# A change to a kernel

A Trainium2 kernel in raw Bass. Each change is traced through the code before it is run; then its result is given, and at the end why.

## The inputs

From the reference program:

~~~python
D_MODEL = 1024
BATCH = 1
SEQ = 256
DEPTH = 1
M_HEADS = 4
M_HEAD_DIM = 128
M_WIDTH = M_HEADS * M_HEAD_DIM
M_CONV = 4
M_CHUNK = 64
A_HEADS = 8
A_HEAD_DIM = 64
A_WIDTH = A_HEADS * A_HEAD_DIM
MOBA_BLOCK = 256
MOBA_TOPK = 3
Q_BLOCK = 64
ROPE_THETA = 10000.0
D_FF = ((8 * D_MODEL + 3 * 256 - 1) // (3 * 256)) * 256
N_MOD = 6
IN_SPLITS = (M_WIDTH, M_WIDTH, M_WIDTH, M_WIDTH, M_HEADS, M_HEADS, A_WIDTH, A_WIDTH, A_WIDTH, D_MODEL, D_MODEL)
D_IN = 4 * M_WIDTH + 2 * M_HEADS + 3 * A_WIDTH + 2 * D_MODEL
F_GATE_OFFSET = 4 * M_WIDTH + M_HEADS
RMS_EPS = 1e-6
DEPTH_2 = 2
N_MEM = 256
EPS = 1e-6
A_WIDTH_2 = 512
CONV_WIDTH = 3
POOL_WINDOWS = (2, 4, 8, 16)
POOL_GROUP = 128
B_WIDTH = 512
C_HEADS = 8
C_LATENT = 128
C_HEAD_DIM = 64
IDX_HEADS = 8
IDX_DIM = 64
DSA_TOPK_MAX = 256
Q_BLOCK_2 = 128
REL_BUCKETS = 32
REL_MAX_DIST = 128
D_HEADS = 4
D_KEY = 128
D_VAL = 128
CHUNK = 64
X_HEADS = 4
X_HEAD_DIM = 256
N_KEYS = 128
N_EXPERTS = 16384
PEER_HEADS = 8
PEER_TOPK = 16
def setup_inputs(seed=0):
    out = dict(first_inputs(seed))
    for name, value in second_inputs(seed + 1).items():
        if name != "x":
            out[name + "_2"] = value
    return out
def setup_inputs(seed=0):
    import zlib
    import numpy as np
    out = dict(_drawn_inputs(seed))
    spreads = {}
    factors = {'norm1_g': 7.333,
     'norm2_g': 4.44,
     'conv_b': 8.0,
     'm_norm_g': 7.896,
     'even_pool_scale_2': 3.864,
     'odd_kv_norm_2': 8.0,
     'odd_hg_norm_2': 8.0,
     'mem_norm_2': 8.0,
     'xattn_norm_2': 8.0,
     'peer_norm_2': 5.382,
     'final_norm_2': 2.826}
    for name, (base, spread) in spreads.items():
        noise = np.random.default_rng([zlib.crc32(name.encode()), seed]).standard_normal(out[name].shape)
        drawn = base * np.exp(spread * noise) if base else spread * noise
        out[name] = jnp.asarray(drawn.astype(out[name].dtype))
    for name, factor in factors.items():
        out[name] = (out[name] * factor).astype(out[name].dtype)
    return out
~~~

## The kernel

This version passes the check below. Parts that the changes do not touch are left out, as marked.

~~~python
from contextlib import ExitStack
import numpy as np
import concourse.bass as bass
from concourse import mybir
ALU = mybir.AluOpType
ACT = mybir.ActivationFunctionType
AXX = mybir.AxisListType.X
F32 = mybir.dt.float32
U32 = mybir.dt.uint32
I32 = mybir.dt.int32
F32R = mybir.dt.float32r
P = 128
S = 256
NT = S // P
# ... lines 15 to 24 left out
CH, CR, CDH = 8, 128, 64
# ... lines 26 to 28 left out
HH, HK = 4, 128
XH, XDH = 4, 256
PH, NK, PK = 8, 128, 16
SEL = PH * PK
LEVELS = [128, 64, 32, 16, 8, 4, 2, 1]
PARTS = 4
PW = 4096 // PARTS
RAW_RING, SPLIT_RING = 6, 3
RING = 8
GROUP = 2
# ... lines 39 to 44 stand in the diff
NCOL = sum(w for _, w in COLS.values())
CONST = {}
for _n, _w in (("ident", P), ("flip", P), ("ones", P), ("causal", 2 * S), ("tri", P), ("freq", 32), ("iota", 16)):
    CONST[_n] = (sum(w for _, w in CONST.values()), _w)
NCONST = sum(w for _, w in CONST.values())
SMALL = {}
for _n, _w in (("gates", KD * 8), ("pool_w", 4 * P), ("w_uv", CH * CDH)):
    SMALL[_n] = (sum(w for _, w in SMALL.values()), _w)
NSMALL = sum(w for _, w in SMALL.values())
# ... lines 54 to 57 left out
NMASK = 2 + (len(LEVELS) - 1) * 2
class Plan:
# ... lines 60 to 63 left out
    def add(self, stage, n=1, taker="vector", marks=None, hold=False):
# ... lines 65 to 84 left out
    def mark(self, stage, i=0):
        return self.fills[self.first[stage][0] + i][0]
    def bank(self, stage, i=0):
        return self.banks[self.first[stage][0] + i]
    def before(self, stage, i=0):
# ... lines 90 to 98 left out
def units_of(plan, name, n, between={}):
# ... lines 100 to 215 left out
def build(nc, io):
    plan = make_plan()
# ... lines 218 to 222 left out
    with ExitStack() as ctx:
        def sb(name, shape, dt=F32):
            return ctx.enter_context(nc.sbuf_tensor(name, shape, dt))
        def sem(name):
            return ctx.enter_context(nc.semaphore(name))
        X = sb("X", [P, NT, D])
# ... lines 229 to 239 left out
        small = sb("small", [P, NSMALL])
# ... lines 241 to 246 left out
        def area(at, *shape):
            n = int(np.prod(shape))
            v = arena[:, at:at + n]
            if len(shape) == 1:
                return v
            names = "abc"[:len(shape)]
            return v.rearrange(f"p ({' '.join(names)}) -> p {' '.join(names)}", **dict(zip(names[1:], shape[1:])))
        def stat(at, *shape):
            n = int(np.prod(shape))
            v = st[:, at:at + n]
            if len(shape) == 1:
                return v
            names = "abc"[:len(shape)]
            return v.rearrange(f"p ({' '.join(names)}) -> p {' '.join(names)}", **dict(zip(names[1:], shape[1:])))
        def named_cols(t, table, name):
            a, n = table[name]
            return t[:, a:a + n]
# ... lines 264 to 266 left out
        freq, iota = named_cols(const, CONST, "freq"), named_cols(const, CONST, "iota")
# ... lines 268 to 294 left out
        p_g = area(3072, NT, SEL)
        p_half, p_tanh, p_w = (area(3328 + SEL * i, SEL) for i in range(3))
# ... lines 297 to 299 left out
        rows = [rows_a[:, i, :] for i in range(3)] + [rows_b[:, i, :] for i in range(3)] + [rows_c[:, i, :] for i in range(2)]
        diag = area(23168, DIAGS, P)
        p_act = area(24192, SEL)
# ... lines 303 to 326 stand in the diff
        h_K0 = area(4496, HH, P)
        h_i = area(5008, NT, 512)
        lb_row = area(6032, 2, 512)
        h_row = area(7056, 512)
# ... lines 331 to 340 stand in the diff
        h_tmp = area(13840, HH, P)
        h_kT = area(14352, HH, P)
        h_g = area(14864, 512)
        yd = area(14864, 512)
        h_x = area(15376, HH, P)
        h_sc = area(15888, HH, P)
# ... lines 347 to 353 stand in the diff
        onehot = arena[0:BUCKETS, 22048:22560]
        rb_sb = arena[0:8, 22560:23072]
        c_rep = gain[:, 0, :].rearrange("p (k n) -> p k n", k=KD)
        x_kT1 = sb("x_kT1", [P, 8, S])
        x_kTs, x_vs = [area(12928, 8, S), x_kT1], [area(14976, NT, D), area(0, NT, D)]
        mem_in = area(15368, NT, D)
        pe_filled = sem("pe_filled")
# ... lines 361 to 365 left out
        def S_(name):
            if name not in named:
                named[name] = sem(name)
            return named[name]
        class Steps:
# ... lines 371 to 377 left out
            def overlap(self, ins):
                n = self.count[id(self.own)] = self.count.get(id(self.own), 0) + 1
                ins.then_inc(self.own, 1)
                if n > 1:
                    self.eng.wait_ge(self.own, n - 1)
            def all(self):
                self.eng.wait_ge(self.own, self.count[id(self.own)])
            def free(self, ins, stage, i=0, wait=True):
                who, n = plan.took(stage, i)
                assert who == self.name
                ins.then_inc(took[who], 1)
                if wait:
                    self.eng.wait_ge(took[who], n)
        def filled(eng, stage, i=0):
            eng.wait_ge(pe_filled, plan.mark(stage, i))
            return banks[:, plan.bank(stage, i), :]
        def after(eng, stage, i=0):
            who, n = plan.took(stage, i)
            eng.wait_ge(took[who], n)
# ... lines 397 to 418 left out
        def row_of(c, j):
            n = c * SEL + j
# ... lines 421 to 426 left out
        norms_by_chain = [(c, n) for c, (l, _) in enumerate(CHAINS) for n in ((7, 8, 9) if l else (5, 6))]
# ... lines 428 to 431 left out
        def _(sp):
            def row(dst, name, at=0, n=None):
                a, w = ROWS[name]
                n = n or w
                return sp.dma_start(dst, io["rows"][0:1, a + at:a + at + n].to_broadcast([P, n]))
            def next_gain(m, read):
                sp.wait_ge(S_("h_ready"), read)
                n, slot = gain_loads[m]
                row(gain[:, slot, :], "norm", n * D, D).then_inc(S_(f"late_gain_in{slot}"), 16)
# ... lines 441 to 447 stand in the diff
                    sp.wait_ge(pe_filled, plan.mark("e_out", 3))
                    load_keys(0)
                elif (stage, i) == ("x_k1", 1):
# ... lines 451 to 457 stand in the diff
                    load_masks(2)
                elif stage == "o_ik.3":
                    load_masks(3)
                elif stage == "o_hq.2":
                    next_gain(2, norms_at(2, 7))
                elif stage == "o_hf.3":
                    next_gain(4, norms_at(2, 9))
                elif i == 0 and stage in ("o_ql.2", "o_ql.3"):
                    c = int(stage[-1])
                    sp.wait_ge(S_("scratch_written"), 16)
                    sp.wait_ge(S_("hscores_ready"), c - 1)
                    src = bass.AP(tensor=bias_scratch.tensor, offset=P * (1 - c % 2), ap=[[1, P], [2 * S, 8], [1, S]])
                    sp.dma_start(hankel.rearrange("p (h s) -> p h s", h=8), src).then_inc(S_("hankel_in"), 16)
                elif i == 0 and stage in ("x_o.2", "x_o.3"):
                    c = int(stage[-1])
                    sp.wait_ge(pe_filled, plan.mark(f"o{c}_s3"))
# ... lines 474 to 478 left out
                elif i == 0 and stage == "o_out.3":
                    next_gain(5, norms_at(3, 7))
            sp.dma_start(X[:], io["x"].rearrange("b (t p) d -> p (b t) d", p=P)).then_inc(S_("x_in"), 16)
            sp.dma_start(const[:], io["const"]).then_inc(S_("const_in"), 16)
            for m in range(PARTS * len(tiles)):
                if m >= RAW_RING:
                    n, part = divmod(m - RAW_RING, PARTS)
                    if n in split:
                        sp.wait_ge(S_("lo_made"), parts_before(n) + part + 1)
                    else:
                        wait_used(sp, n, part)
# ... lines 490 to 495 left out
            for t in range(NT):
                sp.wait_ge(S_("final_ready"), t + 1)
                sp.dma_start(out[:, t, :], H[:, t, :]).then_inc(S_("out_written"), 16)
            sp.wait_ge(S_("out_written"), 16 * NT)
        @block.gpsimd
        def _(po):
# ... lines 502 to 507 left out
            po.dma_start(pos_i[:], io["pos"]).then_inc(S_("pos_in"), 16)
            po.wait_ge(S_("ada_summed"), 3 * PARTS)
            po.dma_start(small[:], io["small"]).then_inc(S_("small_in"), 16)
# ... lines 511 to 517 left out
            def low(stage, i=None):
                first = tile_no[stage]
                count = sum(st == stage for st, _ in tiles) if i is None else 1
                for n in range(first + (i or 0), first + (i or 0) + count):
                    assert parts_before(n) == lows[0]
                    for part in range(PARTS):
# ... lines 524 to 526 left out
                        po.tensor_tensor(W_lo[:, slot, :], W[:, (PARTS * n + part) % RAW_RING, :],
                                         W_hi[:, slot, :].bitcast(F32), ALU.subtract).then_inc(S_("lo_made"), 1)
# ... lines 529 to 535 left out
            po.wait_ge(pe_filled, plan.mark("ada11"))
# ... lines 537 to 540 left out
            po.wait_ge(pe_filled, plan.mark("merge", 15))
# ... lines 542 to 550 left out
            po.wait_ge(pe_filled, plan.mark("down", 3))
# ... lines 552 to 558 left out
            for c, (l, t) in enumerate(CHAINS):
                for j in range(SEL):
                    n, slot, turn = row_of(c, j)
                    if j % (2 * PK) == 0:
                        po.wait_ge(S_("eid_ready"), c * (PH // 2) + j // (2 * PK) + 1)
# ... lines 564 to 569 left out
        def _(pe):
# ... lines 571 to 843 left out
            natural("e_out", 2)
            def odd(c, t):
                kt = t + 1
                turn_norm(c, 7, t)
                dense(f"o_ik.{c}", 0, [(slice(0, P + 8), slice(0, P + 8), False), (cols_at(S, P), cols_at(P + 8, P), True)])
# ... lines 849 to 854 left out
                turn(f"o_kT.{c}", [h_kn[:, b * P:(b + 1) * P] for b in range(HH)])
# ... lines 856 to 858 left out
                def decays(n):
                    bank = claim(f"h_d{n}.{c}")
                    m = h_mask[:, 2 * n if n else t, :]
                    for hd in range(HH):
                        mm = pe.matmul(bank[:, hd * P:(hd + 1) * P], h_f[:, hd * P:(hd + 1) * P], m, start=True, stop=True)
                    mm.then_inc(pe_filled, 1)
                decays(0)
                for n in range(len(LEVELS)):
                    if n + 1 < len(LEVELS):
                        decays(n + 1)
                    feed()
                    if n == 0 and t == 0:
                        continue
                    pe.wait_ge(S_("level_ready"), len(LEVELS) * (c - 2) + n + 1)
# ... lines 873 to 879 stand in the diff
                for hd in range(HH):
                    mm = pe.matmul(bank[:, hd * P:(hd + 1) * P], h_kT[:, hd, :], h_qT[:, hd, :], start=True, stop=True)
                mm.then_inc(pe_filled, 1)
# ... lines 883 to 885 left out
                for hd in range(HH):
                    d = slice(hd * P, (hd + 1) * P)
                    mm = pe.matmul(bank[:, d], h_sc[:, hd, :], h_i[:, t, d], start=True, stop=t == 0)
                    if t:
                        mm = pe.matmul(bank[:, d], h_x[:, hd, :], h_i[:, 0, d], start=False, stop=True)
# ... lines 891 to 904 left out
                def score(u):
                    bank = claim(f"o{c}_s{u}")
                    for h in range(2):
                        hd = 2 * u + h
                        out = bank[:, h * S:h * S + kt * P]
                        pe.matmul(out, o_qT[:, hd, :], o_cT[:, 0:kt * P], start=True, stop=False)
# ... lines 911 to 1034 left out
        def _(act):
# ... lines 1036 to 1054 left out
            def high_S(src, b):
                act.activation(HT_hi[:, b:b + src.shape[1], :], src, ACT.Copy).then_inc(S_("hT_hi"), 1)
# ... lines 1057 to 1061 left out
            def attend(name, units, scale, PT, n_keys, base, sums):
                def probabilities(u):
                    p, t = units[u]
                    act.wait_ge(S_("smax_ready"), base + u + 1)
                    for h in range(2):
                        hd = 2 * p + h
                        step(act.activation(probs[:, u % 2, h * S:(h + 1) * S], scrA[:, u % 2, h * S:(h + 1) * S], ACT.Exp,
                                            bias=stat(612 + 2 * (u % 2) + h, 1), scale=scale,
                                            accum_out=sums[:, t, hd:hd + 1]), "probs_ready" if h else None)
# ... lines 1071 to 1075 left out
            def leave(name, u, p, t, PT, n_keys):
# ... lines 1077 to 1079 left out
                step.free(act.activation(PT[:, 2 * p:2 * p + 2, 0:kt, t * P:(t + 1) * P], src, ACT.Copy),
                          f"{name}_t{u}")
            at = [None, 0]
            def row_weights(g):
                c = at[0]
                e = slice(g * GROUP, (g + 1) * GROUP)
# ... lines 1086 to 1090 left out
                for j in range(g * GROUP, (g + 1) * GROUP):
                    n = row_of(c, j)[0]
                    if n >= DIAGS:
# ... lines 1094 to 1099 stand in the diff
                        row_weights(at[1])
                        at[1] += 1
            def drain():
# ... lines 1103 to 1105 left out
            def take(out, stage, i=0, cut=None, scale=None):
                bank = filled(act, stage, i)
                src = bank if cut is None else bank[:, cut]
                if len(out.shape) == 3:
                    src = src.rearrange("p (a b) -> p a b", a=out.shape[1])
                ins = act.activation(out, src, ACT.Copy) if scale is None else act.activation(out, src, ACT.Copy, scale=scale)
                step.free(ins, stage, i)
# ... lines 1113 to 1115 left out
            def squares(t):
                step(act.activation(H[:, t, :], X[:, t, :], ACT.Square, accum_out=stat(604, 1)), "squares_ready")
# ... lines 1118 to 1122 left out
            step.free(act.activation(stat(448, 2 * KD), filled(act, "ada")[:, 0:2 * KD], ACT.Copy), "ada")
            for i in range(4):
                after(act, "T0", i)
                t, g = i // 2, i % 2
                p = (slice(None), slice(4 * g, 4 * g + 4), slice(t * P, (t + 1) * P))
# ... lines 1128 to 1190 left out
            for i in range(6):
                act.wait_ge(pe_filled, plan.mark(f"ff_u{NF // 2 - 1}") if i < 2 else plan.first["down"][1] + i - 1)
# ... lines 1193 to 1200 left out
            for b in range(2):
                act.wait_ge(pe_filled, plan.first["down"][1] + 5 + b)
# ... lines 1203 to 1218 left out
            act.wait_ge(pe_filled, plan.mark("e_z", 7))
# ... lines 1220 to 1222 left out
            high("e_out", 2)
            high("e_out", i=1)
            def odd(c, t):
                kt = t + 1
                after(act, f"p_v{t}", 1)
                squares(t)
# ... lines 1229 to 1231 left out
                take(o_c[:, t, :], f"o_ik.{c}", cut=slice(0, P + 8))
# ... lines 1233 to 1235 left out
                if c == 2:
                    act.wait_ge(S_("lb_diff"), 1)
                    step(act.activation(lb_row[:, 0, :], lb_row[:, 0, :], ACT.Exp))
                    step(act.activation(lb_row[:, 1, :], lb_row[:, 1, :], ACT.Exp), "lb_exp")
                step.free(act.activation(h_f, filled(act, f"o_hf.{c}"), ACT.Sigmoid), f"o_hf.{c}")
# ... lines 1241 to 1243 left out
                take(o_cT[:, t * P:(t + 1) * P], f"o_cT.{c}", cut=slice(0, P))
# ... lines 1245 to 1247 left out
                take(h_kT, f"o_kT.{c}")
                act.wait_ge(S_("forget_ready"), c - 1)
                step(act.activation(h_f, h_f, ACT.Ln), "hlog_ready")
                feed()
                take(h_qT, f"o_hq.{c}")
# ... lines 1253 to 1261 stand in the diff
                        take(h_x, f"h_s0.{c}")
                    if n + 1 < len(LEVELS):
                        decay(n + 1)
# ... lines 1265 to 1269 left out
                for u in range(4):
# ... lines 1271 to 1275 left out
                    step.free(act.activation(dst, src, ACT.Relu, scale=IDH ** -0.5), f"idx.{c}", u)
# ... lines 1277 to 1280 left out
                def probabilities(u):
                    act.wait_ge(S_("o_max_ready"), 4 * (c - 2) + u + 1)
                    for h in range(2):
                        w = slice(h * S, h * S + kt * P)
                        step(act.activation(o_probs[u % 2][:, w], o_scr[:, u % 2, w], ACT.Exp,
# ... lines 1286 to 1290 left out
                for u in range(4):
                    bank = filled(act, f"o{c}_t{u}")
                    src = bank.rearrange("p (h s t) -> p h s t", h=2, s=NT)[:, :, 0:kt, :]
                    step.free(act.activation(o_PT[:, 2 * u:2 * u + 2, 0:kt, :], src, ACT.Copy), f"o{c}_t{u}")
# ... lines 1295 to 1302 left out
                take_turned(f"o_yT.{c}")
                feed()
                feed(4)
# ... lines 1306 to 1314 stand in the diff
                for i in range(2):
                    feed()
                    take(x_qT[l][:, 4 * i:4 * i + 4, :], f"x_q.{c}", i)
                    feed()
                for p in range(2):
                    act.wait_ge(S_("x_max_ready"), 2 * c + p + 1)
                    bank = filled(act, f"x_s.{c}", p)
                    for h in range(2):
                        w = slice(h * S, (h + 1) * S)
                        ins = act.activation(x_probs[l][:, p, w], bank[:, w], ACT.Exp, bias=stat(612 + 2 * p + h, 1),
                                             scale=XDH ** -0.5, accum_out=stat(272 + 2 * p + h, 1))
                        if h:
                            step.free(ins, f"x_s.{c}", p)
# ... lines 1328 to 1330 left out
                for p in range(2):
                    bank = filled(act, f"x_t.{c}", p)
                    src = bank.rearrange("p (h s t) -> p h s t", h=2, s=NT)
                    step.free(act.activation(x_PT[l][:, 2 * p:2 * p + 2, :, :], src, ACT.Copy), f"x_t.{c}", p)
# ... lines 1335 to 1337 left out
                feed(4)
            def queries(c, l, t):
                after(act, f"x_o.{c}", 1)
# ... lines 1341 to 1346 stand in the diff
                    take(p_qT[l], f"p_q{n}.{c}")
                    feed()
# ... lines 1349 to 1354 stand in the diff
                    for j in range(2):
                        i = 2 * n + j
                        bank = filled(act, "x_k1", i).rearrange("p (b t) -> p b t", b=2)
                        step.free(act.activation(x_kT1[:, 2 * i:2 * i + 2, :], bank, ACT.Copy), "x_k1", i)
                feed(8)
                act.wait_ge(pe_filled, plan.mark("x_v1", 3))
# ... lines 1361 to 1363 left out
            for c, (l, t) in enumerate(CHAINS):
                if c:
                    at[:] = [c - 1, 0]
                if l:
                    odd(c, t)
                cross(c, l, t)
# ... lines 1370 to 1377 stand in the diff
            after(act, "p_v2", 1)
            squares(0)
            drain()
            after(act, "p_v3", 1)
            squares(1)
        @block.vector
        def _(v):
            step = Steps(v, "vector_step", "vector")
            def tt(out, a, b, op, signal=None):
                step(v.tensor_tensor(out, a, b, op), signal)
            def ts(out, a, s1, op0, s2=None, op1=None, signal=None):
                step(v.tensor_scalar(out, a, s1, s2, op0, op1) if op1 else v.tensor_scalar(out, a, s1, None, op0), signal)
            def stt(out, a, s, b, op0, op1, signal=None, accum=None):
                step(v.scalar_tensor_tensor(out=out, in0=a, scalar=s, in1=b, op0=op0, op1=op1, accum_out=accum), signal)
            def rstd(sums, out, width):
                n = sums.shape[-1]
                x, y = stat(480, n), stat(488, n)
                ts(x, sums, 1.0 / width, ALU.mult, EPS, ALU.add)
                step(v.tensor_copy(y, x.bitcast(U32)))
                ts(out.bitcast(U32), y, -0.5, ALU.mult, float(0x5F3759DF), ALU.add)
                for _ in range(3):
                    tt(y, out, out, ALU.mult)
                    stt(y, y, -0.5, x, ALU.mult, ALU.mult)
                    stt(out, y, 1.5, out, ALU.add, ALU.mult)
            def norm(n, src, g, shift=None, signal="h_ready", dst=H):
                v.wait_ge(S_("squares_ready"), NT * (n + 1))
                rstd(stat(604 + n % 2 * NT, NT), stat(608 + n % 2 * NT, NT), D)
                for t in range(NT):
                    stt(dst[:, t, :], src[:, t, :], stat(608 + n % 2 * NT + t, 1), g, ALU.mult, ALU.mult,
# ... lines 1407 to 1422 left out
            def split_T(stage):
                for i in range(4):
# ... lines 1425 to 1429 left out
                    step.free(v.tensor_tensor(HT_lo[p], bank, HT_hi[p].bitcast(F32), ALU.subtract), stage, i, wait=(i == 3))
# ... lines 1431 to 1435 left out
            def take_blocks(stage, n, dst, scale=None, first=0):
                for i in range(first, first + n):
# ... lines 1438 to 1440 left out
                    step.free(ins, stage, i, wait=(i == first + n - 1))
            def softmax_max(name, units, mask, scale, between={}):
                for u, (p, t) in enumerate(units):
# ... lines 1444 to 1449 left out
                    else:
                        ins = v.tensor_tensor(out, bank, mask(t).unsqueeze(1).to_broadcast([P, 2, S]), ALU.add)
# ... lines 1452 to 1613 left out
            for u, (p, t) in enumerate(m_units):
# ... lines 1615 to 1618 left out
                if u >= 2:
                    v.wait_ge(pe_filled, plan.mark(f"m_t{u - 2}"))
                for h in range(2):
                    c = slice(h * S, (h + 1) * S)
                    ins = v.scalar_tensor_tensor(out=probs[:, u % 2, c], in0=bank[:, c], scalar=MDH ** -0.5,
# ... lines 1624 to 1705 left out
            def take_mem_values(l):
                if l:
                    v.wait_ge(pe_filled, plan.mark(f"x_v{l}", 3))
# ... lines 1709 to 1733 left out
            for b in range(4):
                y = e_yT[:, b, :]
                ts(y, e_cu[:, b, 0:S], ec[:, b:b + 1], ALU.mult)
                for j in (1, 2):
                    stt(y, e_cu[:, b, j:j + S], ec[:, 4 * j + b:4 * j + b + 1], y, ALU.mult, ALU.add)
# ... lines 1739 to 1742 left out
            for i in range(2):
                bank = filled(v, "e_pool", i)
                for b in range(2):
                    g = 2 * i + b
                    ins = v.tensor_scalar(e_yT[:, 4 + g, :], bank[:, b * S:(b + 1) * S], ps[:, g:g + 1], None, ALU.mult)
                    if b:
                        step.free(ins, "e_pool", i)
# ... lines 1750 to 1753 left out
            add_to_x("e_out")
            at = [None, 0]
            def dots(g):
                c = at[0]
                l, t = CHAINS[c]
# ... lines 1759 to 1765 left out
                e = slice(g * GROUP, (g + 1) * GROUP)
                a = p_act[:, e]
                step.overlap(v.scalar_tensor_tensor(out=p_half[:, e], in0=a, scalar=0.5, in1=p_g[:, t, e], op0=ALU.mult,
# ... lines 1769 to 1774 stand in the diff
                        dots(at[1])
                        at[1] += 1
            def drain():
                c = at[0]
                l, t = CHAINS[c]
# ... lines 1780 to 1782 left out
                v.wait_ge(rows_done, (c + 1) * SEL)
                for b in range(2):
                    xs = X[:, t, b * BLK:(b + 1) * BLK]
                    step.free(v.tensor_tensor(xs, banks[:, plan.bank(f"p_v{c}", b), :], xs, ALU.add), f"p_v{c}", b)
            def norm1(c, n, t, signal="h_ready"):
                if n < 7:
                    g = gain_of(n)
                else:
                    slot, count = gain_turn[norm_gain[c, n] if n < 10 else 6]
                    v.wait_ge(S_(f"late_gain_in{slot}"), count)
                    g = gain[:, slot, :]
                v.wait_ge(S_("squares_ready"), norms_at(c, n) if n < 10 else NT * 5 + len(norms_by_chain) + t + 1)
                rstd(stat(604, 1), stat(608, 1), D)
                stt(H[:, t, :], X[:, t, :], stat(608, 1), g, ALU.mult, ALU.mult, signal)
            def add_half(stage, i, t):
                xs = X[:, t, i * BLK:(i + 1) * BLK]
                step.free(v.tensor_tensor(xs, filled(v, stage, i), xs, ALU.add), stage, i)
            def odd(c, t):
                kt = t + 1
                n_keys = kt * P
                norm1(c, 7, t)
# ... lines 1804 to 1809 left out
                top = h_x.rearrange("p a b -> p (a b)")
                if c == 2:
                    tt(top, lb_row[:, 0, :], lb_row[:, 1, :], ALU.max)
                    tt(lb_row[:, 0, :], lb_row[:, 0, :], top, ALU.subtract)
                    tt(lb_row[:, 1, :], lb_row[:, 1, :], top, ALU.subtract, "lb_diff")
                feed(2)
                if c == 2:
                    v.wait_ge(S_("lb_exp"), 1)
                    tt(top, lb_row[:, 0, :], lb_row[:, 1, :], ALU.add)
                    step(v.reciprocal(top, top))
                    tt(lb_row[:, 0, :], lb_row[:, 0, :], top, ALU.mult)
# ... lines 1821 to 1828 left out
                step.free(v.tensor_tensor(h_g, filled(v, f"o_hg.{c}"), h_g, ALU.mult), f"o_hg.{c}")
# ... lines 1830 to 1832 left out
                def scores(n):
                    bank = filled(v, f"h_s{n}.{c}").rearrange("p (h t) -> p h t", h=HH)
                    m = h_mask[:, 2 * n + 1, :].unsqueeze(1).to_broadcast([P, HH, P])
                    step.free(v.tensor_tensor(h_sc if n == 1 else h_tmp, bank, m, ALU.mult), f"h_s{n}.{c}")
                    if n > 1:
                        tt(h_sc, h_sc, h_tmp, ALU.add)
                for n in range(len(LEVELS)):
                    after(v, f"h_d{n}.{c}")
# ... lines 1841 to 1850 stand in the diff
                scores(len(LEVELS) - 1)
                bank = filled(v, f"h_diag.{c}").rearrange("p (h t) -> p h t", h=HH)
                step.free(v.tensor_tensor(h_tmp, bank, ident.unsqueeze(1).to_broadcast([P, HH, P]), ALU.mult), f"h_diag.{c}")
# ... lines 1854 to 1856 left out
                score, work, mask = o_score[:, 0:n_keys], o_work[:, 0:n_keys], o_mask[:, 0:n_keys]
                for u in range(4):
                    after(v, f"idx.{c}", u)
                    for h in range(2):
                        hd = head_of(2 * u + h)
                        rel = o_rel[:, u % 2, h * S:h * S + n_keys]
                        if hd == 0:
                            ts(score, rel, o_iw[:, 0:1], ALU.mult)
                        else:
                            stt(score, rel, o_iw[:, hd:hd + 1], score, ALU.mult, ALU.add, "rel_used" if h else None)
                tt(work, score, causal[:, t, 0:n_keys], ALU.add)
                feed()
                for r in range(TOPK // 8):
                    step(v.max(stat(464, 8), work))
                    step(v.match_replace(work, stat(464, 8), work, REMOVED))
                    if r == 3:
                        feed()
                ts(work, work, REMOVED / 2, ALU.is_gt, NEG, ALU.mult)
                tt(mask, work, causal[:, t, 0:n_keys], ALU.add)
# ... lines 1876 to 1879 left out
                step(v.tensor_reduce(sq, h_tmp, AXX, ALU.add))
                rstd(sq, stat(304, 4), P)
                by_head = h_o.rearrange("p (h d) -> p h d", h=HH)
                tt(by_head, by_head, stat(304, 4).unsqueeze(2).to_broadcast([P, HH, P]), ALU.mult)
# ... lines 1884 to 1886 left out
                def largest(u):
# ... lines 1888 to 1891 left out
                    step.free(v.tensor_tensor(out, bank, mask.unsqueeze(1).to_broadcast([P, 2, n_keys]), ALU.add), f"o{c}_s{u}")
                    step(v.tensor_reduce(stat(616, 2), out, AXX, ALU.max))
# ... lines 1894 to 1903 left out
                feed(6)
                add_half(f"o_out.{c}", 0, t)
# ... lines 1906 to 1912 stand in the diff
                    step(v.tensor_reduce(stat(616, 2), bank, AXX, ALU.max))
                    ts(stat(612 + 2 * p, 2), stat(616, 2), -XDH ** -0.5, ALU.mult, signal="x_max_ready")
# ... lines 1915 to 1922 left out
            def top16(jobs):
                for values, index, src, work in jobs:
                    step.overlap(v.max(values[:, 0:8], src))
                for values, index, src, work in jobs:
                    step.overlap(v.max_index(index[:, 0:8], values[:, 0:8], src))
                for values, index, src, work in jobs:
                    step.overlap(v.match_replace(work, values[:, 0:8], src, REMOVED))
                for values, index, src, work in jobs:
                    step.overlap(v.max(values[:, 8:16], work))
                for values, index, src, work in jobs:
                    step.overlap(v.max_index(index[:, 8:16], values[:, 8:16], work))
# ... lines 1934 to 1994 stand in the diff
                if l:
# ... lines 1996 to 2002 stand in the diff
            norm1(3, 10, 0, "final_ready")
            drain()
            norm1(3, 10, 1, "final_ready")
def constants():
# ... lines 2007 to 2020 left out
    put("iota", np.arange(16)[None])
# ... lines 2022 to 2030 left out
    for h in LEVELS[1:]:
# ... lines 2032 to 2038 left out
def lay_out(a):
# ... lines 2040 to 2042 left out
    def cut(w):
# ... lines 2044 to 2064 left out
    for l in range(2):
        if l:
            c0 = 1024
            iq0, ik0, iw0, h0 = c0 + CR, c0 + CR + 512, c0 + CR + 576, c0 + CR + 584
# ... lines 2069 to 2083 left out
    small = np.concatenate([gates, a["even_pool_w_2"][0].transpose(1, 0, 2).reshape(P, -1),
# ... lines 2085 to 2091 left out
    pos = a["positions"].reshape(NT, P).T
# ... lines 2093 to 2106 left out
~~~

## The check

Each version is built for the chip and then run in the instruction-level simulator with its race detector on. The run must end, and the outputs must be finite and agree with the reference within bounds. A version can fail by a data race, a semaphore race, a deadlock, NaN or inf, wrong values, a read of memory that it has not written, or a refusal by the build. The simulator fills memory that was never written with NaN and refuses most reads of bytes that still belong to an earlier tile. The race detector takes semaphore waits and drains, with what follows from them, as order. Queue order serves between TensorE's matmuls and transposes, except in the row-tile case below; on another engine it does not order a compute instruction's write after an earlier compute instruction's read, whatever the distance. It also counts as data races, when nothing orders them, two engines on one PSUM bank and 32-partition quadrant, reads included; two matmuls from different row tiles of one tiling mode into one bank and quadrant; and two Pool instructions in which different Q7 cores both read or both write the same 16 partitions, the cores being counted from each operand's start partition. A wait on an engine's compute instruction covers its earlier compute instructions. Most reads of SBUF or PSUM bytes last written under another tensor's name are refused, padding included.

## Change 1, to the kernel above

~~~diff
--- before.py
+++ after.py
@@ -39,6 +39,7 @@
 GROUPS = SEL // GROUP
 DIAGS = 8
 CHAINS = [(l, t) for l in range(2) for t in range(2)]
+HEADS_AT = {PK * (n - 1) + 3: n for n in range(1, PH // 2)}
 COLS = {}
 for _n, _w in (("c", 8), ("mod1_b", 16), ("norm1", 8), ("b_qk", 8), ("conv_w", 32), ("conv_b", 8), ("even_conv", 12), ("pool_scale", 4)):
     COLS[_n] = (sum(w for _, w in COLS.values()), _w)
@@ -303,24 +304,23 @@
         p_poly = area(24320, SEL)
         p_top = area(24448, PH, PK)
         p_eid = sb("p_eid", [P, NT, SEL], U32)
-        p_idx = sb("p_idx", [P, 16, PK], U32)
-        p_pos = sb("p_pos", [P, PH, PK], U32)
-        p_bits = sb("p_bits", [P, 2, SEL], U32)
+        p_idx = sb("p_idx", [P, 4, PK], U32)
+        p_pos = sb("p_pos", [P, 2, PK], U32)
+        p_bits = sb("p_bits", [P, 2, 2 * PK], U32)
+        p_cand = sb("p_cand", [P, 2 * PK * PK])
+        p_ab = sb("p_ab", [P, 2, 2 * PK])
+        p_i12 = sb("p_i12", [P, 2, 2 * PK])
+        lists = named_cols(small, SMALL, "pool_w").rearrange("p (a b k) -> p a b k", a=2, k=PK)
+        p_v16, p_i16 = lists[:, 0], lists[:, 1]
         def by_layer(a, b, *shape):
             return [area(a, *shape), area(b, *shape)]
         p_keys = by_layer(3712, 7696, 16, NK)
         x_qT = by_layer(5760, 9744, 8, P)
         x_PT = by_layer(6784, 10768, 4, NT, P)
         x_probs = by_layer(7808, 11792, 2, 512)
-        p_qT = by_layer(8832, 12816, 4, P)
+        p_qT = by_layer(8832, 13840, 4, P)
         p_s = by_layer(9344, 13328, 4, NK)
-        p_work = by_layer(9856, 13840, 512)
-        p_cand = by_layer(10368, 14352, 512)
-        p_eq = by_layer(10880, 14864, 2, 512)
-        p_v16 = by_layer(11904, 15888, 16, PK)
-        p_ab = by_layer(12160, 16144, 2, SEL)
-        p_i16 = by_layer(12416, 16400, 16, PK)
-        p_i12 = by_layer(12672, 16656, 2, SEL)
+        p_work = by_layer(9856, 12816, 512)
         o_c = area(3712, NT, P + 8)
         o_cT = area(3984, S)
         o_ikT = area(4240, S)
@@ -331,10 +331,9 @@
         kv_row = area(7568, P)
         h_mask = area(7696, NMASK, P)
         hankel = area(7696, 8 * S)
-        h_E = [area(9744 + 512 * i, HH, P) for i in range(2)]
-        h_KE = [area(10768 + 512 * i, HH, P) for i in range(2)]
-        h_QE = [area(11792 + 512 * i, HH, P) for i in range(2)]
-        h_qT = area(12816, HH, P)
+        h_E = [area(9744 + 512 * i, HH, P) for i in range(3)]
+        h_KE = [area(11280 + 512 * i, HH, P) for i in range(2)]
+        h_qT = area(12304, HH, P)
         h_f = area(13328, 512)
         h_o = area(13328, 512)
         h_kn = area(13840, 512)
@@ -347,7 +346,7 @@
         o_qT = area(9744, 8, P)
         o_iqT = area(10768, 4, P)
         o_rel = area(11280, 2, 512)
-        o_PT = area(11280, 8, NT, P)
+        o_PT = area(10768, 8, NT, P)
         o_scr = area(13328, 2, 512)
         o_probs = [area(14352, 512), area(16400, 512)]
         o_score, o_work, o_mask = (area(15376 + S * i, S) for i in range(3))
@@ -441,7 +440,7 @@
             def load_keys(l):
                 sp.dma_start(p_keys[l].rearrange("p a b -> p (a b)"), io["keys"][l]).then_inc(S_("keys_in"), 16)
             def load_masks(c):
-                sp.wait_ge(S_("eid_ready"), (PH // 2) * c)
+                sp.wait_ge(S_("lists_ready"), (PH // 2) * c)
                 sp.dma_start(h_mask.rearrange("p a b -> p (a b)"), io["masks"]).then_inc(S_("masks_in"), 16)
             def tables(stage, i):
                 if i == 0 and stage == "x_o.0":
@@ -451,7 +450,7 @@
                     next_gain(0, norms_at(1, 5))
                     next_gain(1, norms_at(1, 6))
                 elif stage == "o_ik.2":
-                    sp.wait_ge(S_("eid_ready"), PH)
+                    sp.wait_ge(S_("lists_ready"), PH)
                     row(lb_row.rearrange("p a b -> p (a b)"), "gamma").then_inc(S_("odd_in"), 16)
                     row(h_row, "hg_norm").then_inc(S_("odd_in"), 16)
                     row(kv_row, "kv_norm").then_inc(S_("odd_in"), 16)
@@ -873,7 +872,7 @@
                     bank = claim(f"h_s{n}.{c}")
                     for hd in range(HH):
                         mm = pe.matmul(bank[:, hd * P:(hd + 1) * P], h_KE[n % 2][:, hd, :] if n else h_K0[:, hd, :],
-                                       h_QE[n % 2][:, hd, :], start=True, stop=True)
+                                       h_E[n % 3][:, hd, :], start=True, stop=True)
                     mm.then_inc(pe_filled, 1)
                 after(pe, f"o_hq.{c}")
                 bank = claim(f"h_diag.{c}")
@@ -1094,6 +1093,12 @@
                         act.wait_ge(rows_done, n - DIAGS + 1)
                     act.activation(diag[:, n % DIAGS, :], ident, ACT.Copy, scale=p_w[:, j:j + 1])\
                         .then_inc(S_("diag_ready"), 1)
+                if g in HEADS_AT:
+                    top_exp(c, HEADS_AT[g])
+            def top_exp(c, n):
+                w = p_g[:, CHAINS[c][1], 2 * PK * n:2 * PK * (n + 1)]
+                act.wait_ge(S_("top_ready"), (PH // 2) * c + n + 1)
+                step(act.activation(w, w, ACT.Exp), "top_exp")
             def feed(n=1):
                 for _ in range(n):
                     if at[0] is not None and at[1] < GROUPS:
@@ -1253,9 +1258,9 @@
                 feed()
                 def decay(n):
                     bank = filled(act, f"h_d{n}.{c}")
-                    if n >= 2:
-                        act.wait_ge(S_("level_ready"), len(LEVELS) * (c - 2) + n - 1)
-                    step.free(act.activation(h_E[n % 2].rearrange("p a b -> p (a b)"), bank, ACT.Exp), f"h_d{n}.{c}")
+                    if n >= 3:
+                        act.wait_ge(pe_filled, plan.mark(f"h_s{n - 3}.{c}" if n > 3 or t else f"h_s1.{c}"))
+                    step.free(act.activation(h_E[n % 3].rearrange("p a b -> p (a b)"), bank, ACT.Exp), f"h_d{n}.{c}")
                 decay(0)
                 for n in range(len(LEVELS)):
                     if n == 1 and t:
@@ -1306,9 +1311,10 @@
             def cross(c, l, t):
                 if l:
                     after(act, f"o_out.{c}", 1)
-                else:
-                    after(act, "e_out", 2 + t)
-                squares(t)
+                    squares(t)
+                elif c == 0:
+                    after(act, "e_out", 2)
+                    squares(0)
                 feed()
                 take_turned(f"T5.{c}")
                 feed()
@@ -1341,6 +1347,9 @@
                 squares(t)
                 feed()
                 take_turned(f"T6.{c}")
+                if c == 0:
+                    after(act, "e_out", 3)
+                    squares(1)
                 feed()
                 for n in range(PH // 2):
                     feed()
@@ -1349,6 +1358,8 @@
                     if n:
                         act.wait_ge(S_("lists_ready"), (PH // 2) * c + n)
                     take(p_s[l], f"p_s{n}.{c}")
+                    if n == 1:
+                        top_exp(c, 0)
             def memory():
                 for n in range(2):
                     feed(4)
@@ -1370,8 +1381,6 @@
                 queries(c, l, t)
                 if c == 1:
                     memory()
-                act.wait_ge(S_("top_ready"), c + 1)
-                step(act.activation(p_g[:, t, :], p_g[:, t, :], ACT.Exp), "top_exp")
                 if c:
                     drain()
             at[:] = [3, 0]
@@ -1769,6 +1778,13 @@
                                                     op1=ALU.mult))
                 stt(p_poly[:, e], a, 0.044715, a, ALU.mult, ALU.mult)
                 stt(p_poly[:, e], p_poly[:, e], 1.0, a, ALU.add, ALU.mult, "dots_ready")
+                work = p_work[CHAINS[min(c + 1, 3)][0]]
+                if g + 1 in HEADS_AT:
+                    top_heads(c, HEADS_AT[g + 1], work)
+                elif g - 1 in HEADS_AT:
+                    top_keys(c, HEADS_AT[g - 1], work)
+                elif g - 3 in HEADS_AT:
+                    top_gates(c, HEADS_AT[g - 3])
             def feed(n=1):
                 for _ in range(n):
                     if at[0] is not None and at[1] < GROUPS:
@@ -1841,10 +1857,10 @@
                     if n == 0 and t == 0:
                         tt(h_K0, h_kT, h_E[0], ALU.mult, "level_ready")
                     elif n == 0:
-                        tt(h_QE[0], h_qT, h_E[0], ALU.mult, "level_ready")
+                        tt(h_E[0], h_qT, h_E[0], ALU.mult, "level_ready")
                     else:
-                        step.overlap(v.tensor_tensor(h_KE[n % 2], h_kT, h_E[n % 2], ALU.mult))
-                        tt(h_QE[n % 2], h_qT, h_E[n % 2], ALU.mult, "level_ready")
+                        tt(h_KE[n % 2], h_kT, h_E[n % 3], ALU.mult)
+                        tt(h_E[n % 3], h_qT, h_E[n % 3], ALU.mult, "level_ready")
                     if n >= 2:
                         scores(n - 1)
                     feed()
@@ -1906,7 +1922,8 @@
                 feed(2)
                 add_half(f"o_out.{c}", 1, t)
             def cross(c, l, t):
-                norm1(c, 5 + 3 * l, t)
+                if c != 1:
+                    norm1(c, 5 + 3 * l, t)
                 feed(6)
                 for p in range(2):
                     bank = filled(v, f"x_s.{c}", p).rearrange("p (h s) -> p h s", h=2)
@@ -1934,61 +1951,66 @@
                 step.all()
             def top_lists(l, n):
                 b0 = 4 * n
-                top16([(p_v16[l][:, b0 + j, :], p_idx[:, b0 + j, :], p_s[l][:, j, :], p_work[l][:, j * NK:(j + 1) * NK])
+                top16([(p_v16[:, b0 + j, :], p_idx[:, j, :], p_s[l][:, j, :], p_work[l][:, j * NK:(j + 1) * NK])
                        for j in range(4)])
-                step(v.tensor_copy(p_i16[l][:, b0:b0 + 4, :], p_idx[:, b0:b0 + 4, :]), "lists_ready")
-            def candidates(l, h0, h1):
-                v16 = p_v16[l].rearrange("p (h a) k -> p h a k", a=2)[:, h0:h1]
-                cand = p_cand[l].rearrange("p (h a b) -> p h a b", a=PK, b=PK)
-                shape = [P, h1 - h0, PK, PK]
-                tt(cand, v16[:, :, 0, :].unsqueeze(3).to_broadcast(shape),
+                step(v.tensor_copy(p_i16[:, b0:b0 + 4, :], p_idx[:]), "lists_ready")
+            def top_heads(c, n, work):
+                h0 = 2 * n
+                v16 = p_v16.rearrange("p (h a) k -> p h a k", a=2)[:, h0:h0 + 2]
+                shape = [P, 2, PK, PK]
+                tt(p_cand[:].rearrange("p (h a b) -> p h a b", a=PK, b=PK), v16[:, :, 0, :].unsqueeze(3).to_broadcast(shape),
                    v16[:, :, 1, :].unsqueeze(2).to_broadcast(shape), ALU.add)
-            def top_heads(l, h0, h1):
-                cut = [slice((h - h0) * S, (h - h0 + 1) * S) for h in range(h0, h1)]
-                top16([(p_top[:, h, :], p_pos[:, h, :], p_cand[l][:, c], p_work[l][:, c]) for h, c in zip(range(h0, h1), cut)])
-            def keys_of(l, t, h0, h1):
-                e = slice(h0 * PK, h1 * PK)
-                pos = p_pos[:].rearrange("p h k -> p (h k)")[:, e]
-                step.overlap(v.tensor_scalar(p_bits[:, 0, e], pos, 4, None, ALU.logical_shift_right))
-                step(v.tensor_scalar(p_bits[:, 1, e], pos, 15, None, ALU.bitwise_and))
-                step(v.tensor_copy(p_ab[l][:, :, e], p_bits[:, :, e]))
-                i16 = p_i16[l].rearrange("p (h a) k -> p h a k", a=2)[:, h0:h1]
-                n = (h1 - h0) * PK
-                eq = [p_eq[l][:, a, :] for a in range(2)]
+                cut = [slice(h * S, (h + 1) * S) for h in range(2)]
+                top16([(p_top[:, h0 + h, :], p_pos[:, h, :], p_cand[:, cut[h]], work[:, cut[h]]) for h in range(2)])
+                top = p_top[:, h0:h0 + 2, :]
+                tt(gates_of(c, n), top, top[:, :, 0:1].to_broadcast([P, 2, PK]), ALU.subtract, "top_ready")
+            def gates_of(c, n):
+                return p_g[:, CHAINS[c][1], 2 * PK * n:2 * PK * (n + 1)].rearrange("p (h k) -> p h k", h=2)
+            def top_keys(c, n, work):
+                t, n_top = CHAINS[c][1], 2 * PK
+                pos = p_pos[:].rearrange("p h k -> p (h k)")
+                step.overlap(v.tensor_scalar(p_bits[:, 0, :], pos, 4, None, ALU.logical_shift_right))
+                step(v.tensor_scalar(p_bits[:, 1, :], pos, 15, None, ALU.bitwise_and))
+                step(v.tensor_copy(p_ab[:], p_bits[:]))
+                i16 = p_i16.rearrange("p (h a) k -> p h a k", a=2)[:, 2 * n:2 * n + 2]
+                eq = [p_cand[:], work]
                 for a in range(2):
                     step.overlap(v.tensor_tensor(eq[a].rearrange("p (n m) -> p n m", m=PK),
-                                                 p_ab[l][:, a, e].unsqueeze(2).to_broadcast([P, n, PK]),
-                                                 iota.unsqueeze(1).to_broadcast([P, n, PK]), ALU.is_equal))
+                                                 p_ab[:, a, :].unsqueeze(2).to_broadcast([P, n_top, PK]),
+                                                 iota.unsqueeze(1).to_broadcast([P, n_top, PK]), ALU.is_equal))
                 for a in range(2):
                     eq4 = eq[a].rearrange("p (h k m) -> p h k m", k=PK, m=PK)
-                    step.overlap(v.tensor_tensor(eq4, eq4, i16[:, :, a, :].unsqueeze(2).to_broadcast([P, h1 - h0, PK, PK]),
-                                                 ALU.mult))
+                    step.overlap(v.tensor_tensor(eq4, eq4, i16[:, :, a, :].unsqueeze(2).to_broadcast([P, 2, PK, PK]), ALU.mult))
                 for a in range(2):
-                    step.overlap(v.tensor_reduce(p_i12[l][:, a, e], eq[a].rearrange("p (n m) -> p n m", m=PK), AXX, ALU.add))
+                    step.overlap(v.tensor_reduce(p_i12[:, a, :], eq[a].rearrange("p (n m) -> p n m", m=PK), AXX, ALU.add))
                 step.all()
-                stt(p_eid[:, t, e], p_i12[l][:, 0, e], float(NK), p_i12[l][:, 1, e], ALU.mult, ALU.add, "eid_ready")
+                stt(p_eid[:, t, n_top * n:n_top * (n + 1)], p_i12[:, 0, :], float(NK), p_i12[:, 1, :], ALU.mult, ALU.add,
+                    "eid_ready")
+            def top_gates(c, n):
+                g = gates_of(c, n)
+                v.wait_ge(S_("top_exp"), (PH // 2) * c + n + 1)
+                step(v.tensor_reduce(stat(616, 2), g, AXX, ALU.add))
+                step(v.reciprocal(stat(616, 2), stat(616, 2)))
+                tt(g, g, stat(616, 2).unsqueeze(2).to_broadcast([P, 2, PK]), ALU.mult)
             def queries(c, l, t):
                 norm1(c, 6 + 3 * l, t)
+                if c == 0:
+                    norm1(1, 5, 1)
                 feed(4)
                 for n in range(PH // 2):
                     after(v, f"p_s{n}.{c}")
                     top_lists(l, n)
                     if n < PH // 2 - 1:
                         feed()
-                    candidates(l, 2 * n, 2 * n + 2)
-                    top_heads(l, 2 * n, 2 * n + 2)
-                    keys_of(l, t, 2 * n, 2 * n + 2)
+                    if n == 0:
+                        top_heads(c, 0, p_work[l])
+                        top_keys(c, 0, p_work[l])
+                    elif n == 1:
+                        top_gates(c, 0)
                     if n < PH // 2 - 1:
                         feed()
                 if c == 1:
                     feed(16)
-            def softmax_top(c, t):
-                g = p_g[:, t, :].rearrange("p (h k) -> p h k", h=PH)
-                tt(g, p_top, p_top[:, :, 0:1].to_broadcast([P, PH, PK]), ALU.subtract, "top_ready")
-                v.wait_ge(S_("top_exp"), c + 1)
-                step(v.tensor_reduce(stat(616, 8), g, AXX, ALU.add))
-                step(v.reciprocal(stat(616, 8), stat(616, 8)))
-                tt(g, g, stat(616, 8).unsqueeze(2).to_broadcast([P, PH, PK]), ALU.mult)
             for c, (l, t) in enumerate(CHAINS):
                 if c:
                     at[:] = [c - 1, 0]
@@ -1996,7 +2018,6 @@
                     odd(c, t)
                 cross(c, l, t)
                 queries(c, l, t)
-                softmax_top(c, t)
                 if c:
                     drain()
             at[:] = [3, 0]
~~~

### Trace

1. Inventory, in diff order.
- `HEADS_AT = {3: 1, 19: 2, 35: 3}`, with `GROUPS = 64`.
- `p_idx`, `p_pos` and `p_bits` shrink. `p_cand`, `p_ab` and `p_i12` become separate tensors. `p_v16`/`p_i16` become one shared copy in the `pool_w` columns of `small`.
- `p_qT[1]` moves to 13840 and `p_work[1]` to 12816. `p_eq` goes.
- `h_E` has three slots, `h_QE` goes, `h_KE` moves to 11280, `h_qT` to 12304 and `o_PT` to 10768.
- SP waits `lists_ready` instead of `eid_ready`.
- PE reads `h_E[n % 3]`.
- ScalarE runs `top_exp` per head pair, waits on `h_s{n-3}` in `decay`, and takes chain 1's first squares in chain 0.
- VectorE multiplies in place in `h_E`, and spreads `top_heads`, `top_keys` and `top_gates` over `dots`. `softmax_top` goes.

2. Do the new lists fit? `pool_w` is 4*128 = 512 columns, and 2*16*16 = 512. VectorE passes `filled(v, "e_pool", i)` and `add_to_x("e_out")` before the first `top_lists`, so the pool matmuls have finished reading. The bytes keep the name `small`. New tensors add 512+64+64 columns while three others shrink by 192+96+192, so growth is small.

3. Arena ranges: `h_E` 9744..11280, `h_KE` 11280..12304, `h_qT` 12304..12816, `p_work[1]` 12816..13328, `h_f`/`p_s[1]` from 13328, `p_qT[1]` 13840..14352. The printed odd buffers leave 12816..13328 unused. `x_kTs[0]` starts at 12928, but `p_work[1]` is first written while chain 2 runs, after chain 1's cross scores. `o_PT` 10768..12816 covers `o_iqT` and `o_rel`; its write follows probabilities, which need the mask computed from all of `o_rel`. That dependency orders the reuse.

4. Does the three-slot `h_E` race? `decay(3)` overwrites slot 0. At t=1 it waits for `h_s0`, the PE reader of slot 0. At t=0 it waits for `h_s1`, whose `level_ready` follows the `h_K0` multiply. `decay(4)` waits for `h_s1` and overwrites slot 1. On VectorE, `h_KE[1]` at n=3 is rewritten after `scores(1)` at n=2, and n=7 after `scores(5)` at n=6. The in-place multiply follows the `h_KE` multiply through `tt`, which goes through `step`. No race appears.

5. Early norm: ScalarE's `squares(1)` in `queries(0)` follows `take_turned("T6.0")`, hence after `norm1(0, 6)` has read `stat(604, 1)`. VectorE then does `norm1(1, 5, 1)`, and the `squares_ready` sequence remains (0,5), (0,6), (1,5). `cross(1)` skips both halves. The counts agree.

6. Per-pair counts in chain 0: `at[0]` is None, so `feed()` does nothing. VectorE does lists 0, then `top_heads(0, 0)` makes `top_ready` 1, and `top_keys` makes `eid_ready` 1. ScalarE takes `p_s1` and waits for 1. VectorE's `top_gates(0, 0)` waits for `top_exp` 1. This pair completes.

7. Chain 1: `at = [0, 0]`. Chain 0's pairs 1, 2 and 3 are formed in `dots` at g = 2, 18, 34, their keys at 4, 20, 36, and gates at 6, 22, 38. Chain 1's own pair 0 comes from `queries(1)` whatever the value of `at[1]`. The waits use `(PH // 2) * c + n + 1`: chain 1 pair 0 needs `top_ready >= 5` and `top_exp >= 5`. They assume all four chain 0 pairs come first, hence at least 35 groups before `top_heads(1, 0)`.

8. How many feeds come first on VectorE? Printed ones are `feed(6)` in cross, `feed(4)` in queries, and one after `top_lists(l, 0)`: 11. The rest of cross (1915 to 1922) is left out and may feed more. ScalarE gives a comparison. Its printed cross feeds are 2 + 4 before the scores, matching VectorE's 6, then `feed(4)` at the end. Its queries have about 2 + 8, matching VectorE's 4 + 6. Balance therefore suggests that VectorE's omitted part has about 4 plus whatever ScalarE's few omitted lines hold. Reaching 35 requires 24 there. This count is an inference, not a certainty.

9. Run with 6 omitted feeds: 17 groups, g = 0..16, have passed before `top_heads(1, 0)`. `top_ready` is 1 (chain 0 pair 0), 2 (g=2), then 3 from chain 1 pair 0. `feed()` after it takes g=17, and `feed()` after `top_lists(l, 1)` takes g=18, so `top_heads(0, 2)` makes it 4. VectorE enters `top_gates(1, 0)` and waits `top_exp >= 5`. ScalarE enters `top_exp(1, 0)` and waits `top_ready >= 5`. The fifth increment lies behind VectorE's wait. Each waits on the other for ever.

10. Could stale data be met sooner? `eid_ready` reaches 3 through chain 1's pair 0, and Pool would take that for chain 0's pair 2 at j=64, unwritten in `p_eid`. `RING = 8` rows and about 19 used groups (38 rows) hold Pool near row 46, so this is likely not reached. `top_lists(0, 2)` would also overwrite chain 0's rows 8..11 before keys at g=20, but the stall at n=1 precedes it.

11. Odd chains: their many extra feeds in `odd` (several singles, eight in the level loop, `feed(6)`, `feed(2)`) bring the count far nearer to 39 before queries. The short chain 1 is the weak one.

12. SP's masks: `load_masks(2)` waits for `lists_ready` 8, after chain 1's last read of `p_s[0]`. The old eq and cand areas in this range are gone, so the wait covers it.

13. Weighing: layout, decay and early norm close. The ordering of chain 1's pair 0 against chain 0's later pairs has no wait of its own and rests on feed counts, partly in unseen lines. The printed share is 11 of the 35 required. The forecast is a mutual wait of ScalarE on `top_ready` and VectorE on `top_exp`; if the unseen lines hold 24 or more feeds, that wait can be avoided.

Verdict before the run: it deadlocks (chance of passing: 42 in 100).

### Result

The version deadlocked.

~~~text
DeadlockException: Deadlock detected!
simulate(): machine quiescent with 25 timeline(s) still parked — deadlock:
  Core 0: ACT waits for DVE, DVE waits for ACT.
  Core 0: ACT is stuck at I-12054 (Activation, kernel.py:1101): top_ready (Sem188) is 4 and must be >= 5. DVE I-17373 (TensorTensor, kernel.py:1396) would add 1, but comes 143 instructions after I-17106, where DVE is stuck; 11 more instructions would add to it.
  Core 0: DVE is stuck at I-17106 (TensorReduce, kernel.py:1992): top_exp (Sem189) is 3 and must be >= 5. ACT I-12054 (Activation, kernel.py:1101) w
~~~

## Trying a fix

Steps 7 to 9 found this. ScalarE holds `top_ready` at 4, wanting 5 in `top_exp(1, 0)`; VectorE holds `top_exp` at 3, wanting 5 in `top_gates(1, 0)`. Chain 0's pair 3 is missing. A repair must finish the older chain's pairs before `top_lists` reuses their rows.

~~~diff
--- before.py
+++ after.py
@@ -1096,5 +1096,9 @@
                 if g in HEADS_AT:
                     top_exp(c, HEADS_AT[g])
+            raised = set()
             def top_exp(c, n):
+                if (c, n) in raised:
+                    return
+                raised.add((c, n))
                 w = p_g[:, CHAINS[c][1], 2 * PK * n:2 * PK * (n + 1)]
                 act.wait_ge(S_("top_ready"), (PH // 2) * c + n + 1)
@@ -1360,4 +1364,7 @@
                     take(p_s[l], f"p_s{n}.{c}")
                     if n == 1:
+                        if c:
+                            for m in range(1, PH // 2):
+                                top_exp(c - 1, m)
                         top_exp(c, 0)
             def memory():
@@ -1781,7 +1788,7 @@
                 work = p_work[CHAINS[min(c + 1, 3)][0]]
                 if g + 1 in HEADS_AT:
-                    top_heads(c, HEADS_AT[g + 1], work)
+                    form(top_heads, c, HEADS_AT[g + 1], work)
                 elif g - 1 in HEADS_AT:
-                    top_keys(c, HEADS_AT[g - 1], work)
+                    form(top_keys, c, HEADS_AT[g - 1], work)
                 elif g - 3 in HEADS_AT:
                     top_gates(c, HEADS_AT[g - 3])
@@ -1950,4 +1957,9 @@
                     step.overlap(v.max_index(index[:, 8:16], values[:, 8:16], work))
                 step.all()
+            formed = set()
+            def form(top, c, n, work):
+                if (top, c, n) not in formed:
+                    formed.add((top, c, n))
+                    top(c, n, work)
             def top_lists(l, n):
                 b0 = 4 * n
@@ -1998,4 +2010,8 @@
                     norm1(1, 5, 1)
                 feed(4)
+                if c:
+                    for n in range(1, PH // 2):
+                        form(top_heads, c - 1, n, p_work[l])
+                        form(top_keys, c - 1, n, p_work[l])
                 for n in range(PH // 2):
                     after(v, f"p_s{n}.{c}")
~~~

VectorE forms the older chain's missing heads and keys without waiting for ScalarE. ScalarE raises the missing exponentials after a `lists_ready` wait that already covers those heads, then does the new pair 0. Counts, lists and `p_pos` keep chain order, no pair runs twice, and no space is added. Left-out feeds in chains 2 and 3, where gates still follow `dots`, and the new arena layout could hide a second fault; the first one should be gone. Chance of passing: 77 in 100.

The patched version passed the check.

The run confirms that the patched version ends with right values in all four chains; it was not run on a chip. The patch cures the fault: heads and keys of chain `c - 1` now precede `top_lists(l, 0)`, and their exponentials precede `top_exp(c, 0)`, whatever the feed count. Pairs still unformed there are done in one block, so their spread over `dots` is given up. No hunk was tested alone.

## Why change 1 failed

A count names a pair only if the pairs are raised in that order. `top_exp` and `top_gates` both wait for `(PH // 2) * c + n + 1`, which assumes that the older chain's four pairs came first. The change tied pairs 1 to 3 to `dots` and `row_weights`, while `queries(c)` handled its own pair 0 whatever `at[1]` was.

Before the change every pair of a chain was formed inside its own `queries`. After that `softmax_top` raised `top_ready` once per chain and ScalarE's loop over the chains raised `top_exp` once, with targets of `c + 1`, so no count could be taken for another chain's.

The waits are in the program and each engine's stream is in order, so a chip would hang too.

The trace in hindsight. The trace's forecast was right. Steps 7 to 9 decided it. Step 12 has a false detail: it puts the old eq and cand areas in the masks' range, but `h_mask` covers 7696..9744 while the old `p_cand[0]` and `p_eq[0]` began at 10368 and 10880. Its conclusion about `lists_ready` 8 stands.

Steps 8 and 9 rested on left-out feeds, with six assumed. The result settles that fewer than 35 groups were fed on VectorE before the stop, and that ScalarE had passed group 19 but not 35.

Of step 10, `top_keys(1, 0)` did raise `eid_ready` before the stop, ahead of chain 0's pair 3. Whether Pool took a stale row from it is not shown, and the overwrite of rows 8 to 11 was not reached. The patched version closes both, because the older chain's keys come before the first `top_lists` of the next chain.

To carry over. When work of one chain is spread over the feed slots of the next and both raise one counter whose targets assume chain order, count the feeds on each engine before the next chain's first increment and wait, and check that the last deferred piece comes before them.
